# A change to a kernel

A Trainium2 kernel in Tile for eight cores. Each change is traced through the code before it is run; then its result is given, and at the end why.

## The inputs

From the reference program:

~~~python
D_MODEL = 1024
BATCH = 1
SEQ = 512
DEPTH = 1
DEC_BATCH = 1
DEC_SEQ = 1024
PAST_LEN = 128
GRID_W = 64
NA_HEADS = 8
NA_HEAD_DIM = D_MODEL // 16
NA_WIDTH = NA_HEADS * NA_HEAD_DIM
NA_KH_MAX = 8
NA_KW = 16
GLA_HEADS = 4
GLA_KEY_WIDTH = D_MODEL // 4
GLA_VAL_WIDTH = D_MODEL // 2
GLA_DK = GLA_KEY_WIDTH // GLA_HEADS
GLA_DV = GLA_VAL_WIDTH // GLA_HEADS
GLA_GATE_RANK = 16
GLA_GATE_NORMALIZER = 16.0
GLA_CHUNK = 16
D_FF = 4 * D_MODEL
RMS_EPS = 1e-6
IN_WIDTHS = (NA_WIDTH, NA_WIDTH, NA_WIDTH, GLA_KEY_WIDTH, GLA_KEY_WIDTH, GLA_VAL_WIDTH, GLA_VAL_WIDTH, GLA_GATE_RANK, GLA_GATE_RANK, D_MODEL, D_MODEL)
D_IN = sum(IN_WIDTHS)
kernel_name = 'hybrid_na_gla_encoder'
_first_inputs = setup_float32
_narrow_inputs = setup_float32
~~~

The reference program's inputs, by name, type and shape, before any split over the cores:

~~~text
x_prompt: bfloat16 [1, 512, 1024]
x_sample: bfloat16 [1, 1024, 1024]
norm_mix_g: bfloat16 [1, 1024]
w_in: bfloat16 [1, 1024, 5152]
b_in: bfloat16 [1, 5152]
na_rpb: bfloat16 [1, 8, 15, 31]
gk_fwd_w: bfloat16 [1, 16, 256]
gk_fwd_b: bfloat16 [1, 256]
gk_bwd_w: bfloat16 [1, 16, 256]
gk_bwd_b: bfloat16 [1, 256]
gla_norm_g: bfloat16 [1, 128]
w_br_na: bfloat16 [1, 512, 1024]
w_br_gla: bfloat16 [1, 512, 1024]
w_out: bfloat16 [1, 1024, 1024]
norm_mlp_g: bfloat16 [1, 1024]
w_up: bfloat16 [1, 1024, 4096]
w_down: bfloat16 [1, 4096, 1024]
norm_final_g: bfloat16 [1024]
~~~

## The kernel

This version passes the check below.

~~~python
import concourse.bass as bass
import concourse.tile as tile
from concourse import mybir
from concourse.libnrt import PhysicalAddress, get_dma_mask_from_physical, logical_to_physical_core_id
from concourse.masks import make_identity
BF = mybir.dt.bfloat16
F32 = mybir.dt.float32
ACT = mybir.ActivationFunctionType
OP = mybir.AluOpType
AX = mybir.AxisListType
EPS = 1e-6
NEG = -1.0e30
ALL = ("core_a", "core_b", "hbm")
def input_shard_spec():
    return {
        "x_prompt": (None, ALL, None),
        "x_sample": (None, ALL, None),
        "na_rpb": (None, ALL, None, None),
        "gk_fwd_w": (None, None, ("core_a", "core_b")),
        "gk_bwd_w": (None, None, ("core_a", "core_b")),
        "gk_fwd_b": (None, ("core_a", "core_b")),
        "gk_bwd_b": (None, ("core_a", "core_b")),
    }
class InOrder:
    def __init__(self, tc, eng):
        self.tc, self.eng = tc, eng
    def __getattr__(self, name):
        call = getattr(self.eng, name)
        def run(*a, **k):
            return self.tc.keep_in_program_order(call(*a, **k))
        return run
def kernel(tc, ins, outs):
    nc = tc.nc
    PE, DV, SC, GP, SY = nc.tensor, nc.vector, nc.scalar, nc.gpsimd, nc.sync
    groups = [list(range(8))]
    cst = tc.tile_pool(name="cst", bufs=1)
    wp = tc.tile_pool(name="wp", bufs=4)
    sb_cm = tc.tile_pool(name="sb", bufs=1)
    rot_cm = tc.tile_pool(name="rot", bufs=2)
    psp = tc.tile_pool(name="psp", bufs=1, space=bass.MemoryType.PSUM)
    dr = tc.tile_pool(name="dr", bufs=1, space=bass.MemoryType.DRAM)
    with cst as cst, wp as wp, psp as psp, dr as dr:
        sb = sb_cm.__enter__()
        rot = rot_cm.__enter__()
        def mmps():
            return psp.tile([128, 512], F32, name="mm", bufs=2)
        def tpps():
            return psp.tile([128, 1024], BF, name="tp", bufs=2)
        def atps():
            return psp.tile([128, 512], F32, name="at", bufs=4)
        V = rot.tile([128, 128], BF, name="P", tag="P", bufs=3)
        xs = rot.tile([128, 1024], BF, name="ee", bufs=5)
        xp = rot.tile([64, 1024], BF, name="ee", bufs=5)
        b = ins["b_in"]
        gw = cst.tile([32, 128], BF, name="gw")
        def rows(t):
            return t.rearrange("o (n w) -> (o n) w", w=128)
        V2 = rot.tile([128, 128], BF, name="P", tag="P", bufs=3)
        idn = cst.tile([128, 128], BF, name="idn")
        SC.preload_act_table_set("softplus")
        SY.dma_start(out=xs[:], in_=ins["x_sample"][0])
        SY.dma_start(out=xp[:], in_=ins["x_prompt"][0])
        GP.dma_start(out=V[0:8, :], in_=rows(ins["norm_mix_g"][0:1, :]))
        GP.dma_start(out=V[8:32, :], in_=rows(b[0:1, 0:3072]))
        make_identity(nc, idn[:])
        DV.memset(V2[32:64, :], 0.0)
        DV.memset(gw[:], 0.0)
        mhalf = cst.tile([128, 1], F32, name="mhalf")
        GP.memset(mhalf[:], -0.5)
        hist = []
        def wdma(out, in_):
            d = SY.dma_start(out=out, in_=in_)
            if len(hist) >= 3:
                tc.add_manual_dep(d.ins, hist[-3].ins.name, mybir.DependencyInfo(mybir.DependencyClass.Sync, mybir.DependencyReason.DATA), reason="pace")
            hist.append(d)
            if len(hist) >= 15:
                for _ in range(min(3, len(brs))):
                    rk, p, off, dr_ = brs.pop(0)
                    SY.dma_start(out=bia[rk][p * 16:(p + 1) * 16, :, off:off + 256],
                                 in_=bass.AP(t1.tensor, t1.offset + dr_ * 32, [[rl, 16], [480, 3], [1, 256]]))
        w_in = ins["w_in"][0]
        def load8(u, src, c0):
            for h_ in range(2):
                wdma(u[:, 4 * h_:4 * h_ + 4, :], src[512 * h_:512 * h_ + 512, c0:c0 + 512].rearrange("(k p) c -> p k c", p=128))
        def as4(u):
            return u.rearrange("p k c -> p (k c)").rearrange("p (k c) -> p k c", k=4)
        def load4(u, src):
            for h_ in range(2):
                wdma(as4(u)[:, 2 * h_:2 * h_ + 2, :], src[256 * h_:256 * h_ + 256, :].rearrange("(k p) c -> p k c", p=128))
        def wunit():
            return wp.tile([128, 2, 8, 512], BF, name="w")
        rl = 1440
        T1 = dr.tile([16, rl], BF, name="T1")
        ngt = rot.tile([16, rl], BF, name="fd", bufs=4)
        DV.memset(ngt[:], NEG)
        t1 = T1[:]
        rps = ins["na_rpb"][0, 0]
        def t1_put(c0, n, bk, off, cstep, idx, sstep):
            SY.dma_start(out=bass.AP(t1.tensor, t1.offset + c0 * rl + bk * 480 + off, [[32, 15], [rl + cstep, n], [1, 16]]),
                         in_=bass.AP(rps.tensor, rps.offset + idx, [[31, 15], [sstep, n], [1, 16]]))
        bia = [cst.tile([128, 3, 256 if i == 0 else 384], BF, name=f"bia{i}") for i in range(3)]
        DV.memset(bia[1][:], NEG)
        DV.memset(bia[2][:], NEG)
        ua, ub, uc = wunit(), wunit(), wunit()
        ulr = cst.tile([128, 8, 32], BF, name="ulr")
        SY.dma_start(out=ulr[:], in_=w_in[:, 3072:3104].rearrange("(k p) c -> p k c", p=128))
        load8(ua[:, 0], w_in, 1536)
        SY.dma_start(out=T1[:], in_=ngt[:])
        SY.dma_start(out=gw[0:16, 0:64], in_=ins["gk_fwd_w"][0])
        SY.dma_start(out=gw[16:32, 64:128], in_=ins["gk_bwd_w"][0])
        load8(ua[:, 1], w_in, 2048)
        t1_put(0, 8, 0, 0, 0, 15, -1)
        load8(ub[:, 0], w_in, 1024)
        t1_put(8, 8, 0, 0, 1, 7, 0)
        load8(ub[:, 1], w_in, 0)
        t1_put(0, 16, 1, 0, 1, 7, 0)
        load8(uc[:, 0], w_in, 512)
        t1_put(0, 8, 2, 8, 1, 7, 0)
        load8(uc[:, 1], w_in, 2560)
        t1_put(8, 8, 2, 16, 0, 7, -1)
        ug = []
        brs = []
        for r in range(8):
            brs.append((0, r, 0, 7 - r))
        for r in range(16):
            dr_, rs_ = (7 - r, 0) if r < 5 else ((3, r - 4) if r < 13 else (15 - r, 8))
            brs.append((1 + r // 8, r % 8, (rs_ - 4 * (r // 8)) * 32, dr_))
        for i in range(2):
            u = wunit()
            for j in range(2):
                load8(u[:, j], w_in, 3104 + 512 * i + 1024 * j)
            ug.append(u)
        ubr = wunit()
        for i, n in enumerate(("w_br_na", "w_br_gla")):
            load4(ubr[:, i], ins[n][0])
        uo = wunit()
        for i in range(2):
            load8(uo[:, i], ins["w_out"][0], 512 * i)
        uup = []
        for i in range(2):
            u = wunit()
            for j in range(2):
                load8(u[:, j], ins["w_up"][0], 1024 * i + 512 * j)
            uup.append(u)
        ones = cst.tile([128, 128], BF, name="ones")
        GP.memset(ones[:], 1.0)
        epsc = cst.tile([128, 1], F32, name="epsc")
        GP.memset(epsc[:], EPS)
        P1z = sb.tile([128, 12, 128], BF, name="P1z")
        P2z = sb.tile([128, 12, 128], BF, name="P2z")
        D1z = sb.tile([128, 12, 2, 128], BF, name="D1z")
        D2z = sb.tile([128, 12, 2, 128], BF, name="D2z")
        St = sb.tile([128, 12, 64], F32, name="St")
        Sfz = sb.tile([128, 12, 64], BF, name="Sfz")
        Sbz = sb.tile([128, 12, 64], BF, name="Sbz")
        DV.memset(P1z[:, :, 0:64], 0.0)
        DV.memset(P2z[:, :, 64:128], 0.0)
        DV.memset(Sfz[64:128], 0.0)
        def norm_tok(x, n):
            junk = rot.tile([128, 1024], BF, name="fd", bufs=4)
            ss = rot.tile([128, 1], F32, name="ss")
            SC.activation(out=junk[:n], in_=x[:], func=ACT.Square, accum_out=ss[:n])
            ms = rot.tile([128, 1], F32, name="ms")
            DV.tensor_scalar(out=ms[:n], in0=ss[:n], scalar1=1.0 / 1024, scalar2=EPS, op0=OP.mult, op1=OP.add)
            rs = rot.tile([128, 1], F32, name="rs")
            GP.tensor_tensor(out=rs[:n], in0=ms[:n], in1=mhalf[:n], op=OP.pow)
            un = rot.tile([128, 1024], BF, name="ee", bufs=5)
            DV.tensor_scalar(out=un[:n], in0=x[:], scalar1=rs[:n], scalar2=None, op0=OP.mult)
            return un
        uns = norm_tok(xs, 128)
        unp = norm_tok(xp, 64)
        GP.dma_start(out=V2[32:33, 0:32], in_=b[0:1, 3072:3104])
        GP.dma_start(out=V2[33:34, 0:64], in_=ins["gk_fwd_b"][0:1, :])
        GP.dma_start(out=V2[33:34, 64:128], in_=ins["gk_bwd_b"][0:1, :])
        GP.dma_start(out=V2[34:35, :], in_=ins["gla_norm_g"][0:1, :])
        GP.dma_start(out=V2[0:16, :], in_=rows(b[0:1, 3104:5152]))
        GP.dma_start(out=V2[16:24, :], in_=rows(ins["norm_mlp_g"][0:1, :]))
        GP.dma_start(out=V2[24:32, :], in_=ins["norm_final_g"].rearrange("(n w) -> n w", w=128))
        rmask = cst.tile([128, 4, 128], BF, name="rmask")
        DV.memset(rmask[:], 1.0)
        DV.memset(rmask[:, :, 0:1], 0.0)
        vps = tpps()
        PE.transpose(vps[:, 0:32], V[0:32, :], idn[0:32, 0:32])
        col = cst.tile([128, 96], F32, name="col")
        DV.tensor_copy(out=col[:, 0:32], in_=vps[:, 0:32])
        hb = cst.tile([128, 16], F32, name="hb")
        gn05 = cst.tile([128, 1], F32, name="gn05")
        ngkb = cst.tile([128, 1], F32, name="ngkb")
        uT = cst.tile([128, 8, 192], BF, name="uT")
        xT = cst.tile([128, 8, 192], BF, name="xT")
        def tok_to_feat(ts, tp_, evac):
            pvs = [tpps()[:].rearrange("p (k t) -> p k t", k=4) for _ in range(2)]
            for k in range(8):
                PE.transpose(pvs[k // 4][:, k % 4, 64:192], ts[:, k * 128:(k + 1) * 128], idn[:])
            for k in range(8):
                PE.transpose(pvs[k // 4][:, k % 4, 0:64], tp_[:64, k * 128:(k + 1) * 128], idn[:64, :64])
            for hf in range(2):
                evac(hf, pvs[hf])
        def ev_u(hf, pv):
            for k in range(4):
                kk = hf * 4 + k
                if k % 2 == 0:
                    DV.tensor_scalar(out=uT[:, kk, :], in0=pv[:, k, 0:192], scalar1=col[:, kk:kk + 1], scalar2=None, op0=OP.mult)
                else:
                    SC.activation(out=uT[:, kk, :], in_=pv[:, k, 0:192], func=ACT.Copy, scale=col[:, kk:kk + 1])
        def ev_x(hf, pv):
            SC.copy(out=xT[:, hf * 4:hf * 4 + 4, :], in_=pv[:, :, 0:192])
        tok_to_feat(uns, unp, ev_u)
        tok_to_feat(xs, xp, ev_x)
        vps = tpps()
        PE.transpose(vps[:, 0:64], V2[0:64, :], idn[0:64, 0:64])
        DV.tensor_copy(out=col[:, 32:96], in_=vps[:, 0:64])
        DV.tensor_scalar(out=hb[:], in0=col[:, 32:48], scalar1=0.5, scalar2=None, op0=OP.mult)
        DV.tensor_scalar(out=gn05[:], in0=col[:, 66:67], scalar1=0.5, scalar2=None, op0=OP.mult)
        DV.tensor_scalar(out=ngkb[:], in0=col[:, 65:66], scalar1=-1.0, scalar2=None, op0=OP.mult)
        alt = [0]
        def pjps():
            alt[0] += 1
            return (mmps if alt[0] % 2 else atps)()
        def proj(ps, lhs):
            for k in range(8):
                PE.matmul(ps, lhsT=lhs(k), rhs=uT[:, k, :], start=k == 0, stop=k == 7)
        sA = sb.tile([128, 8, 2, 192], BF, name="sA", tag="a6")
        sQ = sb.tile([128, 8, 192], BF, name="sQ", tag="sq")
        sL = sb.tile([32, 192], BF, name="sL")
        RA = sb.tile([128, 2, 1536], BF, name="RA")
        RQ = sb.tile([128, 1536], BF, name="RQ")
        RL = sb.tile([32, 1536], BF, name="RL", tag="rl")
        SEGS = ((0, 64, 0, 512), (64, 192, 512, 1536))
        pz = pjps()
        proj(pz[0:32, 0:192], lambda k: ulr[:, k, :])
        DV.tensor_scalar(out=sL[:], in0=pz[0:32, 0:192], scalar1=col[0:32, 64:65], scalar2=None, op0=OP.add)
        with tc.collective(replica_groups=groups, shared_outs=[RL[:]], sems=1) as cc:
            (r0,) = cc.sems
            n_ = 0
            for a0, a1, b0, b1 in SEGS:
                n_ += cc.remote_dma_broadcast_einops(RL[:, b0:b1].rearrange("p (r t) -> p r t", r=8), sL[:, a0:a1], remote_sem=r0, repeat="R p t -> S p R t")
            cc.wait_inc(r0, n_, acquire=[RL[:]])
        GP.memset(St[:], 0.0)
        GP.memset(Sbz[0:64], 0.0)
        for t in (D1z, D2z):
            GP.memset(t[:, :, 0, 64:128], 0.0)
            GP.memset(t[:, :, 1, 0:64], 0.0)
        def half_evac(eng, out, pz, a, bcol, scale):
            ap = pz[a * 64:a * 64 + 64, 0:192]
            bc_ = col[a * 64:a * 64 + 64, bcol:bcol + 1]
            if len(out.shape) == 3:
                ap = ap.unsqueeze(1).to_broadcast([64, out.shape[1], 192])
            if eng is SC and scale == 1.0:
                SC.activation(out=out, in_=ap, func=ACT.Identity, bias=bc_)
            else:
                eng.tensor_scalar(out=out, in0=ap, scalar1=bc_, scalar2=scale, op0=OP.add, op1=OP.mult)
        for j in range(4):
            pz = pjps()
            proj(pz[:, 0:192], lambda k: ua[:, 0, k, j * 128:(j + 1) * 128])
            for a in range(2):
                g = 2 * (j % 2) + a
                pr = slice(0, 64) if j < 2 else slice(64, 128)
                half_evac(DV if j < 2 else SC, sA[pr, 2 * g:2 * g + 2, 0, :], pz, a, 20 + j, 0.125 if j < 2 else 1.0)
        def proj_v(u, i):
            for j in range(4):
                pz = pjps()
                proj(pz[:, 0:192], lambda k: u[:, k, j * 128:(j + 1) * 128])
                for a in range(2):
                    half_evac((DV, SC)[a], sA[i * 64:i * 64 + 64, 2 * j + a, 1, :], pz, a, (16, 24)[i] + j, 1.0)
        proj_v(ua[:, 1], 1)
        def ftile():
            return rot.tile([128, 1536], F32, name="fd", bufs=4)
        def etile():
            return rot.tile([128, 1536], BF, name="ee", bufs=5)
        def v12(t):
            return t[:].rearrange("p (n t) -> p n t", t=128)
        def v24(t):
            return t[:].rearrange("p (n t) -> p n t", t=64)
        def bc(t, n):
            return t[:].unsqueeze(2).to_broadcast([128, t.shape[1], n])
        sp_ = ftile()
        for j in range(3):
            pz = atps()
            sl = slice(j * 512, (j + 1) * 512)
            PE.matmul(pz[:, :], lhsT=gw[:], rhs=RL[:, sl], start=True, stop=True)
            SC.activation(out=sp_[:, sl], in_=pz[:], func=ACT.Softplus, scale=-1.0, bias=ngkb[:])
        tc.keep_in_program_order(SC.preload_act_table_set("exp_and_others"))
        proj_v(ub[:, 0], 0)
        with tc.collective(replica_groups=groups, shared_outs=[RA[:]], sems=1) as cc:
            (r0,) = cc.sems
            n_ = 0
            for a0, a1, b0, b1 in SEGS:
                n_ += cc.remote_dma_broadcast_einops(RA[:, :, b0:b1].rearrange("p a (r t) -> p a r t", r=8), sA[:, :, :, a0:a1], remote_sem=r0, rearrange="R p S a t -> S p a R t")
            cc.wait_inc(r0, n_, acquire=[RA[:]])
        X = ftile()
        for j in range(3):
            sl = slice(j * 512, (j + 1) * 512)
            DV.tensor_tensor_scan(out=X[:, sl], data0=rmask[:].rearrange("p n t -> p (n t)"), data1=sp_[:, sl], initial=0.0, op0=OP.mult, op1=OP.add)
        bT = sb.tile([128, 12], F32, name="bT")
        bM = sb.tile([128, 12], F32, name="bM")
        bD = sb.tile([128, 24], F32, name="bD")
        dc = sb.tile([128, 12], F32, name="dc")
        GP.tensor_copy(out=bT[:], in_=v12(X)[:, :, 127])
        GP.tensor_copy(out=bM[:], in_=v12(X)[:, :, 63])
        GP.tensor_copy(out=bD[:], in_=v24(X)[:, :, 31])
        DV.tensor_tensor(out=X[64:128, :], in0=X[64:128, :], in1=sp_[64:128, :], op=OP.subtract)
        f2 = ftile()
        DV.tensor_tensor(out=v12(f2), in0=v12(X), in1=bc(bT, 128), op=OP.subtract)
        f = ftile()
        GP.tensor_tensor(out=v24(f), in0=v24(X), in1=bc(bD, 64), op=OP.subtract)
        for i in range(2):
            for j in range(4):
                pz = pjps()
                u = (ub[:, 1], uc[:, 0])[i]
                proj(pz[:, 0:192], lambda k: u[:, k, j * 128:(j + 1) * 128])
                for a in range(2):
                    half_evac((DV, SC)[i], sQ[i * 64:i * 64 + 64, 2 * j + a, :], pz, a, 8 + 4 * i + j, (0.125, 1.0)[i])
        with tc.collective(replica_groups=groups, shared_outs=[RQ[:]], sems=1) as cc:
            (r0,) = cc.sems
            n_ = 0
            for a0, a1, b0, b1 in SEGS:
                n_ += cc.remote_dma_broadcast_einops(RQ[:, b0:b1].rearrange("p (r t) -> p r t", r=8), sQ[:, :, a0:a1], remote_sem=r0, rearrange="R p S t -> S p R t")
            cc.wait_inc(r0, n_, acquire=[RQ[:]])
        trif = cst.tile([128, 128], BF, name="trif")
        trib = cst.tile([128, 128], BF, name="trib")
        GP.affine_select(out=trif[:], in_=ones[:], pattern=[[1, 128]], compare_op=OP.is_ge, fill=0.0, base=0, channel_multiplier=-1)
        GP.affine_select(out=trib[:], in_=ones[:], pattern=[[-1, 128]], compare_op=OP.is_ge, fill=0.0, base=0, channel_multiplier=1)
        PE, DV, SC = InOrder(tc, PE), InOrder(tc, DV), InOrder(tc, SC)
        sil = cst.tile([128, 4, 192], BF, name="sil")
        tg = cst.tile([128, 8, 2, 192], BF, name="tg")
        held = []
        def silu(g, gg, tt):
            DV.scalar_tensor_tensor(out=sil[:, g, :], in0=tt[:], scalar=1.0, in1=gg[:], op0=OP.add, op1=OP.mult)
        fc = [0]
        def gates():
            for g in range(4):
                fc[0] += 1
                pz = pjps() if fc[0] <= 12 else mmps()
                proj(pz[:, 0:192], lambda k: uc[:, 1, k, g * 128:(g + 1) * 128])
                gg = rot.tile([128, 192], F32, name="gg")
                DV.tensor_scalar(out=gg[:], in0=pz[:, 0:192], scalar1=col[:, 28 + g:29 + g], scalar2=None, op0=OP.add)
                tt = rot.tile([128, 192], BF, name="tt")
                SC.activation(out=tt[:], in_=gg[:], func=ACT.Tanh, scale=0.5)
                held.append((g, gg, tt))
                if len(held) > 1:
                    silu(*held.pop(0))
                yield
            while held:
                silu(*held.pop(0))
            for i in range(2):
                for j in range(2):
                    for f in range(4):
                        fc[0] += 1
                        pz = pjps() if fc[0] <= 12 else mmps()
                        proj(pz[:, 0:192], lambda k: ug[i][:, j, k, f * 128:(f + 1) * 128])
                        ff = i * 4 + f
                        SC.activation(out=tg[:, ff, j, :], in_=pz[:, 0:192], func=ACT.Tanh, scale=0.5, bias=hb[:, j * 8 + ff:j * 8 + ff + 1])
                        yield
        QK1, vv = RA[:, 0], RA[:, 1]
        QK2 = sb.tile([128, 1536], BF, name="QK2", tag="q2")
        sB = sb.tile([64, 8, 192], BF, name="sB")
        RB = sb.tile([64, 8, 192], BF, name="RB")
        nao = cst.tile([128, 4, 192], BF, name="nao")
        glo = cst.tile([128, 4, 192], BF, name="glo")
        P1 = sb.tile([128, 1536], BF, name="P1", tag="rl")
        P2 = sb.tile([128, 1536], BF, name="P2")
        vT = sb.tile([128, 12, 64], BF, name="vT")
        kT = sb.tile([128, 12, 128], BF, name="kT")
        keep = {}
        def gla():
            fm = ftile()
            GP.tensor_tensor(out=v12(fm)[:, :, 0:64], in0=v12(X)[:, :, 0:64], in1=bc(bM, 64), op=OP.subtract)
            GP.tensor_tensor(out=v12(fm)[:, :, 64:128], in0=bc(bM, 64), in1=v12(X)[:, :, 64:128], op=OP.subtract)
            e1, e2, ed1, ed2, em = [etile() for _ in range(5)]
            q1v = QK1.rearrange("p (n t) -> p n t", t=128)
            def tr(src, dst, c0):
                for h0 in (0, 8):
                    n = min(8, 12 - h0)
                    ps = tpps()
                    pv = ps[:].rearrange("p (n t) -> p n t", t=128)
                    for j in range(n):
                        PE.transpose(pv[:, j, :], src[:, (h0 + j) * 128:(h0 + j + 1) * 128], idn[:])
                    SC.copy(out=dst[:, h0:h0 + n, :], in_=pv[:, 0:n, c0:c0 + 64])
            def dz(e, dst, src):
                for hf in range(2):
                    sl = slice(hf * 64, hf * 64 + 64)
                    DV.tensor_tensor(out=dst[:, :, hf, sl], in0=src[:, :, sl], in1=v12(e)[:, :, sl], op=OP.mult)
            def states(lo, L):
                ps = atps()
                pv = ps[:].rearrange("p (n t) -> p n t", t=64)
                for i in range(L - 1):
                    nf, nb_ = lo + i, lo + L - 1 - i
                    PE.matmul(pv[0:64, i, :], lhsT=kT[:, nf, 0:64], rhs=vT[:, nf, :], start=True, stop=True)
                    PE.matmul(pv[64:128, i, :], lhsT=kT[:, nb_, 64:128], rhs=vT[:, nb_, :], start=True, stop=True)
                DV.tensor_copy(out=St[:, lo + 1, :], in_=pv[:, 0, :])
                for i in range(1, L - 1):
                    DV.scalar_tensor_tensor(out=St[:, lo + i + 1, :], in0=St[:, lo + i, :], scalar=dc[:, lo + i:lo + i + 1], in1=pv[:, i, :], op0=OP.mult, op1=OP.add)
            SC.activation(out=e1[:], in_=X[:], func=ACT.Exp, scale=-1.0 / 16)
            SC.activation(out=e2[:], in_=f2[:], func=ACT.Exp, scale=1.0 / 16)
            yield
            DV.tensor_scalar(out=f[:], in0=f[:], scalar1=640.0, scalar2=-640.0, op0=OP.min, op1=OP.max)
            DV.tensor_tensor(out=P1[:], in0=QK1, in1=e1[:], op=OP.mult)
            tr(vv, vT[:], 64)
            yield
            tr(P1[:], kT[:, :, 64:128], 64)
            SC.activation(out=ed1[:], in_=f[:], func=ACT.Exp, scale=-1.0 / 16)
            DV.tensor_copy(out=QK2[0:64, :], in_=QK1[64:128, :])
            DV.tensor_copy(out=QK2[64:128, :], in_=QK1[0:64, :])
            DV.tensor_tensor(out=P2[:], in0=QK2[:], in1=e2[:], op=OP.mult)
            DV.tensor_copy(out=dc[0:64, :], in_=bT[0:64, :])
            for lo, L in ((0, 4), (4, 8)):
                DV.tensor_copy(out=dc[64:128, lo:lo + L], in_=bT[64:128, lo:lo + L][:, ::-1])
            yield
            tr(P2[:], kT[:, :, 0:64], 0)
            SC.activation(out=dc[:], in_=dc[:], func=ACT.Exp, scale=-1.0 / 16)
            SC.activation(out=ed2[:], in_=f[:], func=ACT.Exp, scale=1.0 / 16)
            dz(ed1, D1z, q1v)
            yield
            SC.activation(out=em[:], in_=fm[:], func=ACT.Exp, scale=1.0 / 16)
            dz(ed2, D2z, v12(QK2))
            yield
            states(0, 4)
            yield
            DV.tensor_tensor(out=P1z[:, :, 64:128], in0=q1v[:, :, 64:128], in1=v12(em)[:, :, 64:128], op=OP.mult)
            DV.tensor_tensor(out=P2z[:, :, 0:64], in0=v12(QK2)[:, :, 0:64], in1=v12(em)[:, :, 0:64], op=OP.mult)
            states(4, 8)
            yield
            def scores(g):
                pf, pb = atps(), atps()
                for j in range(4):
                    n = g * 4 + j
                    fv, bv = pf[:, j * 128:(j + 1) * 128], pb[:, j * 128:(j + 1) * 128]
                    for hf in range(2):
                        sl = slice(hf * 64, hf * 64 + 64)
                        PE.matmul(fv[:, sl], lhsT=D2z[0:64, n, hf, :], rhs=D1z[0:64, n, hf, sl], start=True, stop=hf == 0)
                        if hf == 1:
                            PE.matmul(fv[:, sl], lhsT=P2z[0:64, n, :], rhs=P1z[0:64, n, sl], start=False, stop=True)
                    for hf in range(2):
                        sl = slice(hf * 64, hf * 64 + 64)
                        PE.matmul(bv[:, sl], lhsT=D1z[64:128, n, hf, :], rhs=D2z[64:128, n, hf, sl], start=True, stop=hf == 1)
                        if hf == 0:
                            PE.matmul(bv[:, sl], lhsT=P1z[64:128, n, :], rhs=P2z[64:128, n, sl], start=False, stop=True)
                af = rot.tile([128, 4, 128], BF, name="af")
                ab = rot.tile([128, 4, 128], BF, name="ab")
                DV.tensor_tensor(out=af[:], in0=pf[:].rearrange("p (n t) -> p n t", t=128), in1=trif[:].unsqueeze(1).to_broadcast([128, 4, 128]), op=OP.mult)
                DV.tensor_tensor(out=ab[:], in0=pb[:].rearrange("p (n t) -> p n t", t=128), in1=trib[:].unsqueeze(1).to_broadcast([128, 4, 128]), op=OP.mult)
                return af, ab
            def outp(g, af, ab, sG):
                po = mmps()
                lo, L = (0, 4) if g == 0 else (4, 8)
                for j in range(4):
                    n = g * 4 + j
                    i = n - lo
                    ov = po[0:64, j * 128:(j + 1) * 128]
                    cs = slice(n * 128, (n + 1) * 128)
                    todo = [(vT[:, n, :], af[:, j, :]), (vT[:, n, :], ab[:, j, :])]
                    if i > 0:
                        todo.append((Sfz[:, n, :], P1[:, cs]))
                    if i < L - 1:
                        todo.append((Sbz[:, lo + L - 1 - i, :], P2[:, cs]))
                    for m, (l_, r_) in enumerate(todo):
                        PE.matmul(ov, lhsT=l_, rhs=r_, start=m == 0, stop=m == len(todo) - 1)
                if g == 0:
                    SC.copy(out=sG[:, :, 0:64], in_=po[0:64, :].rearrange("p (r t) -> p r t", r=8))
                else:
                    SC.copy(out=sG[:, (g - 1) * 4:g * 4, 64:192], in_=po[0:64, :].rearrange("p (r t) -> p r t", r=4))
            sG = sb.tile([64, 8, 192], BF, name="sG", tag="a6")
            sqg = keep["sqg"] = rot.tile([128, 4, 192], BF, name="ee", bufs=5)
            RG = sb.tile([64, 8, 192], BF, name="RG", tag="q2")
            a0 = scores(0)
            yield
            SC.copy(out=Sfz[0:64, :, :], in_=St[0:64, :, :])
            SC.copy(out=Sbz[64:128, :, :], in_=St[64:128, :, :])
            a1 = scores(1)
            yield
            outp(0, *a0, sG)
            a2 = scores(2)
            yield
            outp(1, *a1, sG)
            yield
            outp(2, *a2, sG)
            with tc.collective(replica_groups=groups, shared_outs=[RG[:]], sems=1) as cc:
                (r0,) = cc.sems
                n1 = cc.remote_dma_broadcast_einops(RG[:], sG[:], remote_sem=r0, rearrange="R p S f -> S p R f")
                cc.wait_inc(r0, n1, acquire=[RG[:]])
            yield
            RGv = RG[:].rearrange("p (j two) t -> p j two t", two=2)
            for hf in range(2):
                DV.tensor_copy(out=glo[hf * 64:hf * 64 + 64], in_=RGv[:, :, hf, :])
            DV.tensor_tensor(out=sqg[:], in0=glo[:], in1=glo[:], op=OP.mult)
            yield
        def gla_norm():
            sqg = keep["sqg"]
            ps = atps()
            for h in range(4):
                PE.matmul(ps[:, h:h + 1], lhsT=sqg[:, h, 64:192], rhs=ones[:, 0:1], start=True, stop=True)
            for h in range(4):
                PE.matmul(ps[0:64, 4 + h:5 + h], lhsT=sqg[:, h, 0:64], rhs=ones[:, 0:1], start=True, stop=True)
            mg_ = rot.tile([128, 8], F32, name="mg_", bufs=1)
            DV.memset(mg_[64:128, 4:8], 1.0)
            DV.tensor_scalar(out=mg_[:, 0:4], in0=ps[:, 0:4], scalar1=1.0 / 128, scalar2=EPS, op0=OP.mult, op1=OP.add)
            DV.tensor_scalar(out=mg_[0:64, 4:8], in0=ps[0:64, 4:8], scalar1=1.0 / 128, scalar2=EPS, op0=OP.mult, op1=OP.add)
            rg = rot.tile([128, 8], BF, name="rg", bufs=1)
            GP.tensor_tensor(out=rg[:], in0=mg_[:], in1=mhalf[:].to_broadcast([128, 8]), op=OP.pow)
            DV.tensor_tensor(out=glo[:], in0=glo[:], in1=sil[:], op=OP.mult)
            yield
            for hf in range(2):
                ps = atps()
                pv = ps[:, 0:384].rearrange("p (a t) -> p a t", a=2)
                for a in range(2):
                    h = 2 * hf + a
                    PE.matmul(pv[:, a, 64:192], lhsT=rg[:, h:h + 1].to_broadcast([128, 128]), rhs=idn[:], start=True, stop=True)
                for a in range(2):
                    h = 2 * hf + a
                    PE.matmul(pv[:, a, 0:64], lhsT=rg[0:64, 4 + h:5 + h].to_broadcast([64, 128]), rhs=idn[0:64, 0:64], start=True, stop=True)
                gv = glo[:, 2 * hf:2 * hf + 2, :]
                DV.scalar_tensor_tensor(out=gv, in0=gv, scalar=gn05[:], in1=pv, op0=OP.mult, op1=OP.mult)
            yield
        nqB = sb.tile([128, 12, 128], BF, name="nqB")
        GP.memset(nqB[0:64], 0.0)
        vW = sb.tile([128, 4, 24 * 32], BF, name="vW", tag="a6")
        W0 = (0, 8, 24, 32)
        vn = sb.tile([128, 25 * 64], BF, name="vn")
        GP.memset(vn[:, 24 * 64:], 0.0)
        nkp = RQ[:, 0:512].rearrange("p (r c) -> p r c", c=64)
        nks = RQ[:, 512:1536].rearrange("p (r c) -> p r c", c=64)
        def na():
            vvr = vv.rearrange("p (r c) -> p r c", c=64)
            for w in range(4):
                GP.tensor_copy(out=vW[:, w].rearrange("p (r c) -> p r c", c=32), in_=vvr[:, :, W0[w]:W0[w] + 32])
            for i in range(3):
                DV.tensor_copy(out=nqB[64:128, 4 * i:4 * i + 4, :].rearrange("p w (r c) -> p r w c", c=16),
                               in_=RQ[0:64, 512 * i:512 * i + 512].rearrange("p (r w c) -> p r w c", w=4, c=16))
            yield
            for w in range(4):
                ps = tpps()
                pv = ps[:, 0:768].rearrange("p (n t) -> p n t", t=128)
                for gi in range(6):
                    PE.transpose(pv[:, gi, :], vW[:, w, gi * 128:(gi + 1) * 128], idn[:])
                DV.tensor_copy(out=vn[:, w * 384:w * 384 + 384].rearrange("p (n t) -> p n t", t=64), in_=pv[:, :, 0:64])
                yield
            def s1(bk_):
                rk, w = bk_ // 4, bk_ % 4
                bk = (0, 1, 1, 2)[w]
                ng = 2 if rk == 0 else 3
                nkey = ng * 128
                ks = slice(W0[w], W0[w] + 32)
                kvw = nkp[:, :, ks] if rk == 0 else nks[:, (rk - 1) * 4:(rk - 1) * 4 + 12, ks]
                sp = atps()
                PE.matmul(sp[:, 0:nkey], lhsT=nqB[:, rk * 4 + w, :], rhs=kvw, start=True, stop=False)
                PE.matmul(sp[:, 0:nkey], lhsT=idn[:], rhs=bia[rk][:, bk, :], start=False, stop=True)
                mx = rot.tile([128, 1], F32, name="mx", bufs=4)
                DV.tensor_reduce(out=mx[:], in_=sp[:, 0:nkey], axis=AX.X, op=OP.max, negate=True)
                P = rot.tile([128, 384], BF, name="P", bufs=3)
                sm = rot.tile([128, 1], F32, name="sm", bufs=4)
                SC.activation(out=P[:, 0:nkey], in_=sp[:, 0:nkey], func=ACT.Exp, bias=mx[:], accum_out=sm[:])
                return P, sm
            def s2(bk_, P, sm):
                nkey = 256 if bk_ < 4 else 384
                rc = rot.tile([128, 1], F32, name="rc", bufs=4)
                DV.reciprocal(out=rc[:], in_=sm[:])
                DV.tensor_scalar(out=P[:, 0:nkey], in0=P[:, 0:nkey], scalar1=rc[:], scalar2=None, op0=OP.mult)
            def s3(bk_, P):
                ng = 2 if bk_ < 4 else 3
                pt = tpps()
                for j in range(ng):
                    PE.transpose(pt[:, j * 128:(j + 1) * 128], P[:, j * 128:(j + 1) * 128], idn[:])
                PT = rot.tile([128, 384], BF, name="PT", bufs=2)
                if bk_ % 2:
                    SC.copy(out=PT[:, 0:ng * 128], in_=pt[:, 0:ng * 128])
                else:
                    DV.tensor_copy(out=PT[:, 0:ng * 128], in_=pt[:, 0:ng * 128])
                return PT
            def s4(bk_, PT):
                rk, w = bk_ // 4, bk_ % 4
                ng = 2 if rk == 0 else 3
                g0 = (0, 2, 3)[rk]
                po = mmps()
                for j in range(ng):
                    PE.matmul(po[:, 0:128], lhsT=vn[:, (w * 6 + g0 + j) * 64:(w * 6 + g0 + j) * 64 + 128], rhs=PT[:, j * 128:(j + 1) * 128], start=j == 0, stop=j == ng - 1)
                if rk == 0:
                    SC.copy(out=sB[0:64, :, 16 * w:16 * w + 16], in_=po[0:64, 0:128].rearrange("p (r c) -> p r c", c=16))
                else:
                    s0 = (rk - 1) * 4
                    for par in range(2):
                        a = 64 + par * 64 + 16 * w
                        SC.copy(out=sB[0:64, s0:s0 + 4, a:a + 16],
                                in_=po[0:64, 0:128].rearrange("p (s two c) -> p s two c", two=2, c=16)[:, :, par, :])
            st = {}
            for t in range(15):
                if t < 12:
                    st[t] = s1(t)
                if 2 <= t < 14:
                    st[t - 2] = s3(t - 2, st[t - 2][0])
                if 1 <= t < 13:
                    s2(t - 1, *st[t - 1])
                if t >= 3:
                    s4(t - 3, st[t - 3])
                yield
        streams = {"g": gla(), "n": na(), "f": gates(), "r": gla_norm()}
        def play(order):
            for c in order:
                next(streams[c], 0)
        play("gf" "gf" "gf" "gf" "gf" "nf" "gnnf" "gnnf" "gnf" "gnf" "gnf" "gnf" "gnf" "nf" "nf" "nnf" "nnn" "nngn")
        with tc.collective(replica_groups=groups, shared_outs=[RB[:]], sems=1) as cc:
            (r0,) = cc.sems
            n1 = cc.remote_dma_broadcast_einops(RB[:], sB[:], remote_sem=r0, rearrange="R p S f -> S p R f")
            cc.wait_inc(r0, n1, acquire=[RB[:]])
        play("rfrf" "r")
        for c in "gnfr":
            for _ in streams[c]:
                pass
        PE, DV, SC = nc.tensor, nc.vector, nc.scalar
        RBv = RB[:].rearrange("p (j two) t -> p j two t", two=2)
        for hf in range(2):
            DV.tensor_copy(out=nao[hf * 64:hf * 64 + 64], in_=RBv[:, :, hf, :])
        rot_cm.__exit__(None, None, None)
        sb_cm.__exit__(None, None, None)
        sb_cm = tc.tile_pool(name="sb2", bufs=1, reuse_waits="tile")
        rot_cm = tc.tile_pool(name="rot2", bufs=2, reuse_waits="tile")
        sb = sb_cm.__enter__()
        rot = rot_cm.__enter__()
        cnt = [0]
        def wnext():
            cnt[0] += 1
            if cnt[0] <= 4:
                return sb.tile([128, 2, 8, 512], BF, name=f"w2_{cnt[0]}")
            return wunit()
        for i in range(2, 4):
            u = wnext()
            for j in range(2):
                load8(u[:, j], ins["w_up"][0], 1024 * i + 512 * j)
            uup.append(u)
        udn = []
        for i in range(4):
            u = wnext()
            for j in range(2):
                load4(u[:, j], ins["w_down"][0, (2 * i + j) * 512:(2 * i + j + 1) * 512, :])
            udn.append(u)
        mg = sb.tile([128, 8, 192], BF, name="mg")
        ubv = [ubr[:, i].rearrange("p k c -> p (k c)").rearrange("p (k c) -> p k c", k=4) for i in range(2)]
        for f_ in range(8):
            ps = pjps()
            for i, src in enumerate((nao, glo)):
                for k in range(4):
                    PE.matmul(ps[:, i * 192:(i + 1) * 192], lhsT=ubv[i][:, k, f_ * 128:(f_ + 1) * 128], rhs=src[:, k, :], start=k == 0, stop=k == 3)
            mt = rot.tile([128, 2, 192], BF, name="mt")
            DV.scalar_tensor_tensor(out=mt[:], in0=tg[:, f_], scalar=1.0, in1=ps[:, 0:384].rearrange("p (a t) -> p a t", a=2), op0=OP.add, op1=OP.mult)
            DV.tensor_tensor(out=mg[:, f_, :], in0=mt[:, 0, :], in1=mt[:, 1, :], op=OP.add)
        h1 = sb.tile([128, 8, 192], F32, name="h1")
        u2 = sb.tile([128, 8, 192], BF, name="u2")
        psn = psp.tile([128, 512], F32, name="tp", bufs=2)
        for f_ in range(8):
            ps = pjps()
            for k in range(8):
                PE.matmul(ps[:, 0:192], lhsT=uo[:, f_ // 4, k, (f_ % 4) * 128:(f_ % 4 + 1) * 128], rhs=mg[:, k, :], start=k == 0, stop=k == 7)
            DV.scalar_tensor_tensor(out=h1[:, f_, :], in0=ps[:, 0:192], scalar=0.5, in1=xT[:, f_, :], op0=OP.mult, op1=OP.add)
            sq = rot.tile([128, 192], BF, name="sq")
            SC.activation(out=sq[:], in_=h1[:, f_, :], func=ACT.Square)
            DV.tensor_scalar(out=u2[:, f_, :], in0=h1[:, f_, :], scalar1=col[:, 48 + f_:49 + f_], scalar2=None, op0=OP.mult)
            PE.matmul(psn[:, 0:192], lhsT=ones[:], rhs=sq[:], start=f_ == 0, stop=f_ == 7)
        rn2 = sb.tile([128, 192], F32, name="rn2")
        DV.tensor_scalar(out=rn2[:], in0=psn[:, 0:192], scalar1=1.0 / 1024, scalar2=EPS, op0=OP.mult, op1=OP.add)
        DV.reciprocal(out=rn2[:], in_=rn2[:])
        hd = sb.tile([128, 32, 192], BF, name="hd")
        for f_ in range(32):
            ps = pjps()
            u = uup[f_ // 8]
            for k in range(8):
                PE.matmul(ps[:, 0:192], lhsT=u[:, (f_ // 4) % 2, k, (f_ % 4) * 128:(f_ % 4 + 1) * 128], rhs=u2[:, k, :], start=k == 0, stop=k == 7)
            rl_ = rot.tile([128, 192], BF, name="rl_")
            SC.activation(out=rl_[:], in_=ps[:, 0:192], func=ACT.Relu)
            DV.tensor_tensor(out=hd[:, f_, :], in0=rl_[:], in1=rl_[:], op=OP.mult)
        udv = [[as4(u[:, j]) for j in range(2)] for u in udn]
        def to_rank0(cc, sem, dst, src):
            for arm in tc.SwitchCoreId([mybir.EngineType.Pool], n=256):
                rank = arm.logical % 8
                home = [logical_to_physical_core_id(arm.logical - rank + r, arm.node_id_4, trn_type="TRN2") for r in range(8)]
                pa = PhysicalAddress.from_phys(home[0])
                masks = [get_dma_mask_from_physical(h, home[0]) for h in home]
                cc.remote_dma(dst[:, rank, :], src[:], remote_sem=sem, pid=pa.pnc, routing_id=pa.rid, dma_engine_mask=masks[rank])
                if rank == 0:
                    cc.wait_inc(sem, sum(bin(m).count("1") for m in masks), acquire=[dst[:]])
        Es = wp.tile([128, 8, 1024], BF, name="w")
        Ep = wp.tile([64, 8, 1024], BF, name="w")
        DV.memset(Es[:], 0.0)
        DV.memset(Ep[:], 0.0)
        home_cc = tc.collective(replica_groups=groups, shared_outs=[Es[:], Ep[:]], sems=2)
        cc = home_cc.__enter__()
        for lo, n in ((64, 128), (0, 64)):
            E, sem = (Es, cc.sems[0]) if n == 128 else (Ep, cc.sems[1])
            pt = tpps()
            pq = atps()
            for f_ in range(8):
                ps = pjps()
                for k in range(32):
                    PE.matmul(ps[:, 0:n], lhsT=udv[k // 8][(k // 4) % 2][:, k % 4, f_ * 128:(f_ + 1) * 128], rhs=hd[:, k, lo:lo + n], start=k == 0, stop=k == 31)
                h2 = rot.tile([128, n], F32, name=f"h2{n}")
                DV.tensor_tensor(out=h2[:], in0=ps[:, 0:n], in1=rn2[:, lo:lo + n], op=OP.mult)
                DV.tensor_tensor(out=h2[:], in0=h2[:], in1=h1[:, f_, lo:lo + n], op=OP.add)
                sq = rot.tile([128, n], BF, name=f"sq{n}")
                SC.activation(out=sq[:], in_=h2[:], func=ACT.Square)
                hg = rot.tile([128, n], BF, name=f"hg{n}")
                DV.tensor_scalar(out=hg[:], in0=h2[:], scalar1=col[:, 56 + f_:57 + f_], scalar2=None, op0=OP.mult)
                PE.matmul(pq[0:n, 0:1], lhsT=sq[:], rhs=ones[:, 0:1], start=f_ == 0, stop=f_ == 7)
                PE.transpose(pt[0:n, f_ * 128:(f_ + 1) * 128], hg[:], idn[:])
            O = sb.tile([n, 1024], BF, name=f"O{n}")
            rf = sb.tile([n, 1], F32, name=f"rf{n}")
            DV.tensor_scalar(out=rf[:], in0=pq[0:n, 0:1], scalar1=1.0 / 1024, scalar2=EPS, op0=OP.mult, op1=OP.add)
            GP.tensor_tensor(out=rf[:], in0=rf[:], in1=mhalf[0:n], op=OP.pow)
            DV.tensor_scalar(out=O[:, 0:512], in0=pt[0:n, 0:512], scalar1=rf[:], scalar2=None, op0=OP.mult)
            SC.activation(out=O[:, 512:1024], in_=pt[0:n, 512:1024], func=ACT.Copy, scale=rf[:])
            to_rank0(cc, sem, E, O)
            out = outs[1 if n == 128 else 0][0].rearrange("(r t) d -> t r d", t=n)
            for h in range(2):
                SY.dma_start(out=out[:, 4 * h:4 * h + 4, :], in_=E[:, 4 * h:4 * h + 4, :])
        home_cc.__exit__(None, None, None)
        rot_cm.__exit__(None, None, None)
        sb_cm.__exit__(None, None, None)
~~~

## The check

Each version is built for the chip and then run in the instruction-level simulator with its race detector on. The run must end, and the outputs must be finite and agree with the reference within bounds. A version can fail by a data race, a semaphore race, a deadlock, NaN or inf, wrong values, a read of memory that it has not written, or a refusal by the build. The simulator fills memory that was never written with NaN and refuses most reads of bytes that still belong to an earlier tile. Tile gives a tile its slot at its first write; tiles of one tag take their slots in the order in which the code first writes them, while other ready work may be reordered; a deadlock over slots is found when the kernel is built. The race detector takes semaphore waits and drains, with what follows from them, as order. Queue order serves between TensorE's matmuls and transposes, except in the row-tile case below; on another engine it does not order a compute instruction's write after an earlier compute instruction's read, whatever the distance. It also counts as data races, when nothing orders them, two engines on one PSUM bank and 32-partition quadrant, reads included; two matmuls from different row tiles of one tiling mode into one bank and quadrant; and two Pool instructions in which different Q7 cores both read or both write the same 16 partitions, the cores being counted from each operand's start partition. A wait on an engine's compute instruction covers its earlier compute instructions. Most reads of SBUF or PSUM bytes last written under another tensor's name are refused, padding included.

## Change 1, to the kernel above

~~~diff
--- before.py
+++ after.py
@@ -48,14 +48,14 @@
             return psp.tile([128, 1024], BF, name="tp", bufs=2)
         def atps():
             return psp.tile([128, 512], F32, name="at", bufs=4)
-        V = rot.tile([128, 128], BF, name="P", tag="P", bufs=3)
+        V = rot.tile([128, 128], BF, name="P", tag="P", bufs=4)
         xs = rot.tile([128, 1024], BF, name="ee", bufs=5)
         xp = rot.tile([64, 1024], BF, name="ee", bufs=5)
         b = ins["b_in"]
         gw = cst.tile([32, 128], BF, name="gw")
         def rows(t):
             return t.rearrange("o (n w) -> (o n) w", w=128)
-        V2 = rot.tile([128, 128], BF, name="P", tag="P", bufs=3)
+        V2 = rot.tile([128, 128], BF, name="P", tag="P", bufs=4)
         idn = cst.tile([128, 128], BF, name="idn")
         SC.preload_act_table_set("softplus")
         SY.dma_start(out=xs[:], in_=ins["x_sample"][0])
@@ -102,7 +102,7 @@
         DV.memset(bia[1][:], NEG)
         DV.memset(bia[2][:], NEG)
         ua, ub, uc = wunit(), wunit(), wunit()
-        ulr = cst.tile([128, 8, 32], BF, name="ulr")
+        ulr = sb.tile([128, 8, 32], BF, name="ulr", tag="pq")
         SY.dma_start(out=ulr[:], in_=w_in[:, 3072:3104].rearrange("(k p) c -> p k c", p=128))
         load8(ua[:, 0], w_in, 1536)
         SY.dma_start(out=T1[:], in_=ngt[:])
@@ -222,7 +222,7 @@
                 PE.matmul(ps, lhsT=lhs(k), rhs=uT[:, k, :], start=k == 0, stop=k == 7)
         sA = sb.tile([128, 8, 2, 192], BF, name="sA", tag="a6")
         sQ = sb.tile([128, 8, 192], BF, name="sQ", tag="sq")
-        sL = sb.tile([32, 192], BF, name="sL")
+        sL = sb.tile([32, 192], BF, name="sL", tag="kt")
         RA = sb.tile([128, 2, 1536], BF, name="RA")
         RQ = sb.tile([128, 1536], BF, name="RQ")
         RL = sb.tile([32, 1536], BF, name="RL", tag="rl")
@@ -359,9 +359,9 @@
         nao = cst.tile([128, 4, 192], BF, name="nao")
         glo = cst.tile([128, 4, 192], BF, name="glo")
         P1 = sb.tile([128, 1536], BF, name="P1", tag="rl")
-        P2 = sb.tile([128, 1536], BF, name="P2")
+        P2 = sb.tile([128, 1536], BF, name="P2", tag="pq")
         vT = sb.tile([128, 12, 64], BF, name="vT")
-        kT = sb.tile([128, 12, 128], BF, name="kT")
+        kT = sb.tile([128, 12, 128], BF, name="kT", tag="kt")
         keep = {}
         def gla():
             fm = ftile()
@@ -394,8 +394,8 @@
             SC.activation(out=e1[:], in_=X[:], func=ACT.Exp, scale=-1.0 / 16)
             SC.activation(out=e2[:], in_=f2[:], func=ACT.Exp, scale=1.0 / 16)
             yield
+            DV.tensor_tensor(out=P1[:], in0=QK1, in1=e1[:], op=OP.mult)
             DV.tensor_scalar(out=f[:], in0=f[:], scalar1=640.0, scalar2=-640.0, op0=OP.min, op1=OP.max)
-            DV.tensor_tensor(out=P1[:], in0=QK1, in1=e1[:], op=OP.mult)
             tr(vv, vT[:], 64)
             yield
             tr(P1[:], kT[:, :, 64:128], 64)
@@ -547,14 +547,12 @@
                 PE.matmul(sp[:, 0:nkey], lhsT=idn[:], rhs=bia[rk][:, bk, :], start=False, stop=True)
                 mx = rot.tile([128, 1], F32, name="mx", bufs=4)
                 DV.tensor_reduce(out=mx[:], in_=sp[:, 0:nkey], axis=AX.X, op=OP.max, negate=True)
-                P = rot.tile([128, 384], BF, name="P", bufs=3)
+                P = rot.tile([128, 384], BF, name="P", bufs=4)
                 sm = rot.tile([128, 1], F32, name="sm", bufs=4)
                 SC.activation(out=P[:, 0:nkey], in_=sp[:, 0:nkey], func=ACT.Exp, bias=mx[:], accum_out=sm[:])
                 return P, sm
-            def s2(bk_, P, sm):
+            def s2(bk_, P, sm, rc):
                 nkey = 256 if bk_ < 4 else 384
-                rc = rot.tile([128, 1], F32, name="rc", bufs=4)
-                DV.reciprocal(out=rc[:], in_=sm[:])
                 DV.tensor_scalar(out=P[:, 0:nkey], in0=P[:, 0:nkey], scalar1=rc[:], scalar2=None, op0=OP.mult)
             def s3(bk_, P):
                 ng = 2 if bk_ < 4 else 3
@@ -562,10 +560,7 @@
                 for j in range(ng):
                     PE.transpose(pt[:, j * 128:(j + 1) * 128], P[:, j * 128:(j + 1) * 128], idn[:])
                 PT = rot.tile([128, 384], BF, name="PT", bufs=2)
-                if bk_ % 2:
-                    SC.copy(out=PT[:, 0:ng * 128], in_=pt[:, 0:ng * 128])
-                else:
-                    DV.tensor_copy(out=PT[:, 0:ng * 128], in_=pt[:, 0:ng * 128])
+                DV.tensor_copy(out=PT[:, 0:ng * 128], in_=pt[:, 0:ng * 128])
                 return PT
             def s4(bk_, PT):
                 rk, w = bk_ // 4, bk_ % 4
@@ -578,31 +573,32 @@
                     SC.copy(out=sB[0:64, :, 16 * w:16 * w + 16], in_=po[0:64, 0:128].rearrange("p (r c) -> p r c", c=16))
                 else:
                     s0 = (rk - 1) * 4
-                    for par in range(2):
-                        a = 64 + par * 64 + 16 * w
-                        SC.copy(out=sB[0:64, s0:s0 + 4, a:a + 16],
-                                in_=po[0:64, 0:128].rearrange("p (s two c) -> p s two c", two=2, c=16)[:, :, par, :])
+                    SC.copy(out=sB[0:64, s0:s0 + 4, 64:192].rearrange("p s (two v) -> p s two v", two=2)[:, :, :, 16 * w:16 * w + 16],
+                            in_=po[0:64, 0:128].rearrange("p (s two c) -> p s two c", two=2, c=16))
             st = {}
-            for t in range(15):
+            for t in range(16):
                 if t < 12:
                     st[t] = s1(t)
-                if 2 <= t < 14:
-                    st[t - 2] = s3(t - 2, st[t - 2][0])
                 if 1 <= t < 13:
-                    s2(t - 1, *st[t - 1])
-                if t >= 3:
-                    s4(t - 3, st[t - 3])
+                    rc = rot.tile([128, 1], F32, name="rc", bufs=4)
+                    DV.reciprocal(out=rc[:], in_=st[t - 1][1][:])
+                if 3 <= t < 15:
+                    st[t - 3] = s3(t - 3, st[t - 3][0])
+                if 1 <= t < 13:
+                    s2(t - 1, *st[t - 1], rc)
+                if t >= 4:
+                    s4(t - 4, st[t - 4])
                 yield
         streams = {"g": gla(), "n": na(), "f": gates(), "r": gla_norm()}
         def play(order):
             for c in order:
                 next(streams[c], 0)
-        play("gf" "gf" "gf" "gf" "gf" "nf" "gnnf" "gnnf" "gnf" "gnf" "gnf" "gnf" "gnf" "nf" "nf" "nnf" "nnn" "nngn")
+        play("ggf" "gf" "gf" "gf" "nf" "gnnf" "gnnf" "gnf" "gnf" "gnf" "gnf" "gnf" "nf" "nf" "nfn" "nfn" "ngn" "rnn")
         with tc.collective(replica_groups=groups, shared_outs=[RB[:]], sems=1) as cc:
             (r0,) = cc.sems
             n1 = cc.remote_dma_broadcast_einops(RB[:], sB[:], remote_sem=r0, rearrange="R p S f -> S p R f")
             cc.wait_inc(r0, n1, acquire=[RB[:]])
-        play("rfrf" "r")
+        play("ffrr")
         for c in "gnfr":
             for _ in streams[c]:
                 pass
@@ -679,8 +675,8 @@
                     cc.wait_inc(sem, sum(bin(m).count("1") for m in masks), acquire=[dst[:]])
         Es = wp.tile([128, 8, 1024], BF, name="w")
         Ep = wp.tile([64, 8, 1024], BF, name="w")
-        DV.memset(Es[:], 0.0)
-        DV.memset(Ep[:], 0.0)
+        GP.memset(Es[:], 0.0)
+        GP.memset(Ep[:], 0.0)
         home_cc = tc.collective(replica_groups=groups, shared_outs=[Es[:], Ep[:]], sems=2)
         cc = home_cc.__enter__()
         for lo, n in ((64, 128), (0, 64)):
@@ -704,8 +700,9 @@
             rf = sb.tile([n, 1], F32, name=f"rf{n}")
             DV.tensor_scalar(out=rf[:], in0=pq[0:n, 0:1], scalar1=1.0 / 1024, scalar2=EPS, op0=OP.mult, op1=OP.add)
             GP.tensor_tensor(out=rf[:], in0=rf[:], in1=mhalf[0:n], op=OP.pow)
-            DV.tensor_scalar(out=O[:, 0:512], in0=pt[0:n, 0:512], scalar1=rf[:], scalar2=None, op0=OP.mult)
-            SC.activation(out=O[:, 512:1024], in_=pt[0:n, 512:1024], func=ACT.Copy, scale=rf[:])
+            for h in range(2):
+                sl = slice(h * 512, h * 512 + 512)
+                DV.tensor_scalar(out=O[:, sl], in0=pt[0:n, sl], scalar1=rf[:], scalar2=None, op0=OP.mult)
             to_rank0(cc, sem, E, O)
             out = outs[1 if n == 128 else 0][0].rearrange("(r t) d -> t r d", t=n)
             for h in range(2):
~~~

### Trace

1. Hunks in order.
 - V, V2 and P: tag "P" goes from 3 to 4 slots.
 - `ulr` moves from `cst` to `sb`, tag "pq", shared with P2. `sL` takes tag "kt", shared with kT. Both are one-slot tags.
 - The P1 product and the clamp of `f` swap places.
 - `s2` receives `rc`, which the loop now computes. PT is evacuated on VectorE only.
 - `s4` merges two ScalarE copies into one with a 4-D pattern.
 - The na loop grows to `range(16)`: s3 runs at `t - 3` and s4 at `t - 4`.
 - The first `play` string is rewritten, and the later one becomes "ffrr".
 - The Es and Ep memsets move to GpSimd. The two O halves both go to VectorE.

2. Does tag "P" with 4 slots fit the deeper loop? P(t) is first written in s1(t), scaled by s2 at trip t+1, and transposed by s3 at trip t+3.
 - V and V2 take slots 0 and 1, P(0) and P(1) take 2 and 3, and P(2) takes V's slot. V was last read by the early `PE.transpose(vps[:, 0:32], V[0:32, :], ...)`.
 - P(4) at trip 4 needs P(0), last read by s3(0) at trip 3. P(11) at trip 11 needs P(7), last read at trip 10.
 - Each release precedes the next first write in program order, so there is no cycle.

3. Are the shared slots "pq" and "kt" safe? `ulr` is last read by the `pz[0:32, 0:192]` projection, long before `DV.tensor_tensor(out=P2[:], ...)`, which writes all 1536 columns. `sL` is last read by the RL broadcast. kT columns 64:128 come from `tr(P1[:], ...)` and columns 0:64 from `tr(P2[:], ...)`, with all 12 blocks covered by h0 = 0 (8) and h0 = 8 (4). `states` first reads kT after both. No byte of the older tile is read under the new name.

4. Does space grow? Tag P gains one slot of 768 bytes per partition. `ulr` gives back 512 bytes in `cst`, and `sL` gives back 384. The total does not grow.

5. Does the swap of P1 and the clamp matter? P1 reads QK1 and e1, and the clamp touches only `f`. `f` is next read by the ed1 exponential one step later. The operands are disjoint.

6. Is `rc` sound? At trip t, `DV.reciprocal(out=rc[:], in_=st[t - 1][1][:])` takes `sm` from the tuple stored by s1(t-1). s3(t-3) overwrites only st[t-3], and s2(t-1) then uses st[t-1], still a tuple. At t = 1 that is st[0]; at t = 12 it is st[11]. For s3, trip 3 replaces st[0] and trip 14 replaces st[11]. PT has 2 slots: PT(t-3) is written at trip t, and PT(t-5) was read by s4 at trip t-1. The indices agree.

7. Is the merged sB copy equal to the old pair? For window w, the output is `sB[0:64, s0:s0+4, 64:192]` split as (two, 64), columns 16w to 16w+16: absolute 64 + 64·two + 16w, the same as the old `a`. Input and output are both [64, 4, 2, 16], and only ScalarE reads PSUM here. The addressing matches.

8. Does the new order deadlock tag "a6" (sA, vW, sG)? vW is written at n-step 1 and read at n-steps 2 to 5. sG is first written at g-step 10.
 - g count: "ggf" 2, three "gf" 5, two "gnnf" 7, then the third "gnf" is 10. n stands at 5 after the second "gnnf".
 - vW is finished before sG's first write, and nothing waits in a circle.
 - g-step 13 falls in "ngn", before the first "r" in "rnn", so `sqg` and `glo` exist for the norm.

9. Does the new play string finish na before sB is sent? The generator yields once after vW and nqB, four times in the transpose loop, then 16 times in `for t in range(16)`: 21 steps. Trip t completes on `next` number 6 + t.
 - Counting n in the new string: "nf" 1; "gnnf" 3; "gnnf" 5; five "gnf" 10; "nf" 11; "nf" 12; "nfn" 14; "nfn" 16; "ngn" 18; "rnn" 20.
 - Twenty calls end with trip t = 14, which runs s3(11) and s4(10).
 - Trip 15, which holds only s4(11), has not been traced.
 - The old string also holds 20 (1, 3, 5, 10, 11, 12, 14, 17, 20), which matched its 5 + 15 steps.

10. What does s4(11) write? rk = 2, w = 3, s0 = 4: `sB[0:64, 4:8, ...]` at columns 112:128 and 176:192. Other windows cover 16w offsets 0, 16 and 32 for w = 0, 1, 2; rk = 1 covers only s 0:4; and rk = 0 covers only columns 0:64. No other writer reaches those bytes, and no memset of sB is printed.

11. What reads them next? Straight after the first `play`, `cc.remote_dma_broadcast_einops(RB[:], sB[:], ...)` is traced over all of sB. `play("ffrr")` has no n, so trip 15 runs only in `for c in "gnfr": for _ in streams[c]`. Tile follows dependencies in traced order, so the late s4(11) becomes a write after the DMA's read and cannot be moved before it. On every schedule the broadcast reads 64 partitions × 4 × 32 elements that nothing has written. If the read were let through, NaN would go to RB, then nao, then the output projection.

12. The rest, briefly. GpSimd memsets of Es and Ep write SBUF, which is legal. They start at partition 0, so each core writes its own 16 partitions, and `shared_outs` names both tiles for the collective. VectorE reading `pt` halves with the `rf` scalar is legal, and both halves of O are written before `to_rank0`. No fault appears here.

13. Weighing: the slots, indices and operands of the other hunks close. The missing twenty-first n step is certain on every schedule. It is met at the RB broadcast as a read of never-written sB bytes, ahead of any NaN that would follow downstream. The forecast is a failure by uninitialised read, with NaN as the less likely label.

Verdict before the run: it reads memory that it has not written, or goes out of bounds (chance of passing: 3 in 100).

### Result

The version read memory that it had not written, or went out of bounds.

~~~text
concourse.bass_interp.WorkerFailure: Worker process crashed during simulation: 5 (exit code 1), 7 (exit code 1)
Worker 5 raised RuntimeError: Attempt to read data for sbuf tensor sB_612 (id: 72) accessed memory that's partially uninitialized
(The other workers' errors are in this exception's `raised`, and on stderr.)
~~~

## Trying a fix

Steps 9 and 11 name it: the message's `sB_612` is `sB`, partially uninitialized because 20 "n" calls serve 21 steps and s4(11) follows the RB broadcast. Workers 5 and 7 are named; the other workers' errors are not printed. A twenty-first "n" before the send supplies the missing writes.

~~~diff
--- before.py
+++ after.py
@@ -594,5 +594,5 @@
             for c in order:
                 next(streams[c], 0)
-        play("ggf" "gf" "gf" "gf" "nf" "gnnf" "gnnf" "gnf" "gnf" "gnf" "gnf" "gnf" "nf" "nf" "nfn" "nfn" "ngn" "rnn")
+        play("ggf" "gf" "gf" "gf" "nf" "gnnf" "gnnf" "gnf" "gnf" "gnf" "gnf" "gnf" "nf" "nf" "nfn" "nfn" "ngn" "rnnn")
         with tc.collective(replica_groups=groups, shared_outs=[RB[:]], sems=1) as cc:
             (r0,) = cc.sems
~~~

The first string now holds 21 "n" calls, so trip 15 writes columns 112:128 and 176:192 of `sB[0:64, 4:8]` before the broadcast. s4(11) takes only an `mmps` tile and PT(11), both free of any cycle, and no tile or byte is added. The remaining risk is a second fault in an untested hunk, such as the shared "pq" and "kt" slots or the merged copy, but their order and indices close. Chance of passing: 90 in 100.

The patched version passed the check.

The pass confirms that one more "n" before the send is enough, and that no second fault hid behind the first under this check; the patched version was not run on a chip. The patch cures the fault: the bytes hold their values when sent. It gives up no part of the change. The remaining hunks passed only together, so none is proven alone. The numbers of the try agree with the printed lines, and no other `play` string needs a letter.

## Why change 1 failed

The rule that decides the case is the check's own: most reads need bytes already written, and the broadcast's read of `sB` is one of them. Tile keeps the traced order of a read and a later write, so a draining loop placed after the send cannot supply them. Before the change 1 + 4 + 15 steps met 20 letters, which protected the send. By the code a chip would be harmed too (not run): the unset bytes would go out and the right values never would.

The trace in hindsight. Steps 9 to 11 decided it, and they hold. The result settles step 13's choice of label: the read is refused at the broadcast, ahead of any NaN downstream. Step 10 rested on no memset of sB being printed, and the result agrees. The pass of the patched version shows that the remaining hunks, closed in steps 2 to 8 and 12, pass the check together; it settles nothing about the chip.

To carry over. When a generator stream gains a pipeline trip, recount its yields against the letters that `play` gives it before the transfer that reads its output; a later draining loop runs the leftover trip too late.
